# A change to a kernel

A Trainium2 kernel in raw Bass. Each change is traced through the code before it is run; then its result is given, and at the end why.

## The inputs

From the reference program:

~~~python
D_MODEL = 2048
BATCH = 1
SEQ = 256
DEPTH = 1
D_MIX = D_MODEL
SB_HEAD_DIM = 64
SB_WIDTH = D_MIX // 4
SB_HEADS = SB_WIDTH // SB_HEAD_DIM
SSM_WIDTH = D_MIX // 4
SSM_GROUP_CH = 16
SSM_GROUPS = SSM_WIDTH // SSM_GROUP_CH
SSM_STATE = 64
DIFF_WIDTH = D_MIX - SB_WIDTH - SSM_WIDTH
DIFF_HEAD_DIM = 64
DIFF_V_DIM = 2 * DIFF_HEAD_DIM
DIFF_HEADS = DIFF_WIDTH // DIFF_V_DIM
IN_COLS = 3 * SB_WIDTH + SSM_WIDTH + 3 * DIFF_WIDTH
N_GROUPS = 4
EXPERTS_PER_GROUP = 8
N_EXPERTS = N_GROUPS * EXPERTS_PER_GROUP
TOP_K_IN_GROUP = 2
D_EXPERT = D_MODEL // 4
Q_BLOCK = 128
EPS = 1e-6
kernel_name = 'hybrid_sb_s5_diffattn_hmoe'
~~~

The reference program's inputs, by name, type and shape:

~~~text
x: float32 [1, 256, 2048]
norm_mix_g: float32 [1, 2048]
w_in: float32 [1, 2048, 5120]
sb_norm_g: float32 [1, 512]
ssm_lam_re: float32 [1, 32, 64]
ssm_lam_im: float32 [1, 32, 64]
ssm_b_re: float32 [1, 32, 64, 16]
ssm_b_im: float32 [1, 32, 64, 16]
ssm_c_re: float32 [1, 32, 16, 64]
ssm_c_im: float32 [1, 32, 16, 64]
ssm_d: float32 [1, 32, 16]
ssm_log_dt: float32 [1, 32]
ssm_w_glu: float32 [1, 512, 512]
ssm_b_glu: float32 [1, 512]
ssm_norm_g: float32 [1, 512]
diff_lq1: float32 [1, 64]
diff_lk1: float32 [1, 64]
diff_lq2: float32 [1, 64]
diff_lk2: float32 [1, 64]
diff_subln_g: float32 [1, 128]
w_out: float32 [1, 2048, 2048]
norm_ffn_g: float32 [1, 2048]
router_group_w: float32 [1, 2048, 4]
router_group_b: float32 [1, 4]
router_expert_w: float32 [1, 4, 2048, 8]
router_expert_b: float32 [1, 4, 8]
expert_w1: float32 [1, 32, 2048, 512]
expert_w3: float32 [1, 32, 2048, 512]
expert_w2: float32 [1, 32, 512, 2048]
final_norm_g: float32 [2048]
~~~

## The kernel

This version passes the check below. Parts that the changes do not touch are left out, as marked.

~~~python
import concourse.bass as bass
from concourse import mybir
from contextlib import ExitStack
import math
D = 2048
T = 256
P = 128
TB = T // P
DC = D // P
SBW = D // 4
SBH = SBW // 64
SSW = D // 4
# ... lines 13 to 16 left out
NG, EPG = 4, 8
NE = NG * EPG
DE = D // 4
EC = DE // P
# ... lines 21 to 27 left out
SLOT = 64
QE = P // SLOT
ITERS = NE // QE
PASSES = T // SLOT
EXTRA = 8
# ... lines 33 to 36 left out
OUT_UNITS = [[(8 * half + c, o) for c in range(8)] for o, half in ((0, 0), (1, 0))]
# ... lines 38 to 54 left out
def build(nc, x, norm_mix_g, w_in, sb_norm_g, lam_re, lam_im, b_re, b_im, c_re, c_im, ssm_d, log_dt,
          w_glu, b_glu, ssm_norm_g, lq1, lk1, lq2, lk2, subln_g, w_out, norm_ffn_g,
          rg_w, rg_b, re_w, re_b, e_w1, e_w3, e_w2, final_g, out):
    F = mybir.dt.float32
    BF = mybir.dt.bfloat16
# ... lines 60 to 65 left out
    with ctx:
        def sb(name, shape, dt=F):
            return ctx.enter_context(nc.sbuf_tensor(name, shape, dt))
        def sem(name):
            return ctx.enter_context(nc.semaphore(name))
        ring4_at = -(-nc.sbuf_base // 32) * 32
        ring4 = sb("ring4", [P, 4 * UW])
        reg_e = sb("reg_e", [P, 2 * UW])
# ... lines 74 to 79 stand in the diff
        act_lo = nc.alloc_sbuf_tensor_at("act_lo", [P, DC, T], R, offset=ring4_at + 4 * 2 * UW)
# ... lines 81 to 87 stand in the diff
            return (j + 4) % SLOTS_B
        def used(n_, k):
            return n_ * 6 + SLOTS_B + k
        def unit(s):
            return slot(s).rearrange("p (c n) -> p c n", n=512)
        def unit2(s):
            return slot(s).rearrange("p (c n) -> p c n", n=D)
        def v3(ap, b):
            return ap.rearrange("p (a b) -> p a b", b=b)
        xt = v3(reg_x[:, :], D)
        h_T = v3(reg_y[:, :], T)
        yT = v3(reg_y[:, :], T)
        xn = v3(reg_y[:, :], D)
# ... lines 101 to 103 left out
        s_ab = [reg_d[:, i * 1024:(i + 1) * 1024].rearrange("p (k r t) -> p k r t", k=2, t=T) for i in range(2)]
        s_v = [v3(reg_d[:, 2048 + i * 512:2560 + i * 512], T) for i in range(2)]
        s_w = v3(reg_d[:, 3072:3584], T)
        s_df = [reg_d[:, 3584 + i * 1024:4608 + i * 1024].rearrange("p (k r t) -> p k r t", k=2, t=T) for i in range(2)]
        s_s = [v3(reg_d[:, 5632 + i * 512:6144 + i * 512], T) for i in range(2)]
# ... lines 109 to 132 left out
        ident = sb("ident", [P, P])
        ones = sb("ones", [P, P])
        tri_neg = sb("tri_neg", [P, P])
        ones_neg = sb("ones_neg", [P, P])
        ident_b = sb("ident_b", [P, P], BF)
# ... lines 138 to 140 left out
        smask_b = sb("smask_b", [P, P], BF)
        stack2 = sb("stack2", [P, SLOT])
        rowm = sb("rowm", [P, 4])
        cmask = sb("cmask", [P, 2])
        iota_i = reg_s[:, 3072:3072 + SLOT].bitcast(I32)
        iota_s = sb("iota_s", [P, SLOT])
        prow = sb("prow", [DC, 4, P])
        pcol = sb("pcol", [P, 64])
        g_mix, g_ffn = pcol[:, 0:16], pcol[:, 16:32]
# ... lines 150 to 152 left out
        sw = sb("sw", [P, 24, ST])
        scol = sw[:, 19:24, :]
        pw = sb("pw", [P, 4, ST])
        dt2 = sb("dt2", [ST, 2])
        ki = sb("ki", [P, ST], I32)
        crT = sb("crT", [P, 2, ST, 32])
        lamv = sb("lamv", [P, 4, 64])
        lam_s = sb("lam_s", [P, 8])
        rmsc = sb("rmsc", [P, 16])
# ... lines 162 to 167 stand in the diff
            return (pj[b], pj[2 + b], at[2 + b], pj[b])[o]
        ring_in = [sem(f"ring_in{i}") for i in range(SLOTS_B)]
        row_hi = sem("row_hi")
        row_lo = sem("row_lo")
# ... lines 172 to 174 left out
        slot_free = sem("slot_free")
        x_in = [sem(f"x_in{i}") for i in range(2)]
        lam_in = sem("lam_in")
        par_in = sem("par_in")
        c_in = sem("c_in")
        lq_in = sem("lq_in")
# ... lines 181 to 186 stand in the diff
        b_zero = sem("b_zero")
        gchain = sem("gchain")
        vchain = sem("vchain")
        achain = sem("achain")
# ... lines 191 to 245 left out
        hn_s = sem("hn_s")
        h_hi = sem("h_hi")
# ... lines 248 to 255 left out
        rt_e = sem("rt_e")
        rk_done = sem("rk_done")
        rk_ready = sem("rk_ready")
        e_sel = sem("e_sel")
# ... lines 260 to 273 stand in the diff
        f_rs = sem("f_rs")
        f_out = sem("f_out")
        f_st = sem("f_st")
        block = ctx.enter_context(nc.Block())
        hi = reg_t[:, 0:2048].bitcast(BF).rearrange("p (b d) -> p b d", d=D)
        mid = reg_t[:, 2048:4096].bitcast(BF).rearrange("p (b d) -> p b d", d=D)
        lo = reg_s[:, 0:2048].bitcast(BF).rearrange("p (b d) -> p b d", d=D)
        lg = v3(reg_s[:, 2048:2048 + 2 * 36], 36)
        sel = v3(reg_s[:, 2128:2128 + 2 * NE], NE)
        selb = reg_s[:, 2256:2256 + NE].bitcast(BF).rearrange("p (b e) -> p b e", e=NE)
        x_cnt = reg_s[:, 2192:2192 + NE]
        x_q = v3(reg_s[:, 2288:2288 + 2 * NE], NE)
        rtmp = reg_s[:, 2352:2352 + 256]
        posx = v3(reg_s[:, 2608:2608 + 2 * (NE + EXTRA)], NE + EXTRA)
        gatx = v3(reg_s[:, 2688:2688 + 2 * (NE + EXTRA)], NE + EXTRA)
        pos, gat = posx[:, :, 0:NE], gatx[:, :, 0:NE]
        x_n = reg_s[:, 2768:2768 + NE]
        x_c = reg_s[:, 2800:2800 + NE]
        x_e = reg_s[:, 2832:2832 + NE]
# ... lines 293 to 295 left out
        x_in_e = v3(reg_s[:, 2900:2900 + EXTRA * NE], NE)
        x_t = reg_s[:, 3156:3156 + 2 * EXTRA * NE].rearrange("p (b x e) -> p b x e", b=2, e=NE)
# ... lines 298 to 300 left out
        r_goh, r_xg, r_ex, r_desc = r_(128, NG), r_(136, 5), r_(146, 5), rtmp[:, 156:164]
        r_big = rtmp[:, 164:228].rearrange("p (b k e) -> p b k e", b=2, e=EPG)
        xeT = v3(reg_y[:, 0:2048], P)
        a1 = reg_y[:, 2048:2560]
# ... lines 305 to 327 stand in the diff
            for b in range(TB):
                sp.dma_start(xt[:, b, :], x_v[:, b, :]).then_inc(x_in[b], 16)
            sp.dma_start(spar[:, 0, :], lam_re.rearrange("l (j h) n -> (l j) (h n)", h=2)).then_inc(lam_in, 16)
            sp.dma_start(spar[:, 1, :], lam_im.rearrange("l (j h) n -> (l j) (h n)", h=2)).then_inc(lam_in, 16)
            sp.dma_start(dt2[:, :], log_dt.rearrange("l (j h) -> (l j) h", h=2)).then_inc(lam_in, 16)
            sp.dma_start(prow[:, 0, :], norm_mix_g.rearrange("l (c p) -> (l c) p", p=P)).then_inc(par_in, 16)
            sp.dma_start(prow[:, 1, :], norm_ffn_g.rearrange("l (c p) -> (l c) p", p=P)).then_inc(par_in, 16)
            for i, r in enumerate((sb_norm_g, ssm_norm_g, b_glu)):
                sp.dma_start(prow[4 * i:4 * i + 4, 2, :], r.rearrange("l (c p) -> (l c) p", p=P)).then_inc(par_in, 16)
            sp.dma_start(prow[12:16, 2, :], ssm_d.rearrange("l (q g) c -> (l q) (g c)", q=4)).then_inc(par_in, 16)
            sp.dma_start(prow[0:1, 3, :], subln_g).then_inc(par_in, 16)
            def later_parameters():
                for k, (cn, c) in enumerate(((cnat, c_re), (cnat2, c_im))):
                    cv = c.rearrange("l (q g) c n -> (l g c) q n", q=4)
                    for d in range(2):
                        sp.dma_start(cn[:, :, d, :], cv).then_inc(c_in, 16)
                for i, r in enumerate((lq1, lk1, lq2, lk2)):
                    sp.dma_start(lamv[:, i, :], r.broadcast_to([P, 64])).then_inc(lq_in, 16)
                for k in range(NG):
# ... lines 347 to 352 stand in the diff
                s = n % SLOTS_A
                if n < 2 * NB:
                    c0 = BLOCKS[n // 2][2]
                    src = w_in_u[:, 8 * (n % 2):8 * (n % 2) + 8, c0:c0 + 512]
                else:
                    (c0, o), (c1, o1) = OUT_UNITS[n - 2 * NB][0], OUT_UNITS[n - 2 * NB][-1]
                    src = w_out_u[:, c0:c1 + 1, 512 * o:512 * o1 + 512]
                if n >= SLOTS_A:
                    sp.wait_ge(row_lo, 8 * (n - SLOTS_A + 1))
                sp.dma_start(slot(s).rearrange("p (c n) -> p c n", n=src.shape[-1]), src).then_inc(ring_in[s], 16)
                if n == 1:
                    later_parameters()
                if n == 12:
                    sp.wait_ge(bu_done, ST)
                    for b in range(TB):
                        sp.dma_start(xt[:, b, :], x_v[:, b, :]).then_inc(x2_in, 16)
            def item(n_, e):
                for k in range(6):
                    s = slot_of(k)
                    sp.wait_ge(slot_free, n_ * 6 + k + 1)
                    w = (w1_v, w3_v, w2_v)[k // 2]
                    src = w[:, ds(e, 1), k % 2, :, :]
                    sp.dma_start(unit(s) if k < 4 else unit2(s), src.rearrange("p e c n -> p (e c) n")).then_inc(ring_in[s], 16)
            with sp.Fori(0, NE) as e:
                item(e, e)
            sp.wait_ge(rk_ready, 2)
            extra = sp.value_load(n_extra[0:1, 0:1], min_val=0, max_val=EXTRA - 1)
# ... lines 380 to 382 left out
            for k in range(2 * TB):
                sp.wait_ge(f_out, k + 1)
                w = slice(D // 2 * (k % 2), D // 2 * (k % 2) + D // 2)
                sp.dma_start(out_v[:, k // 2, w], xt[:, k // 2, w]).then_inc(f_st, 16)
            sp.wait_ge(f_st, 16 * 2 * TB)
        @block.gpsimd
        def _(g):
# ... lines 390 to 428 left out
            def lows(done):
                while row[0] < min(done + BUFS, ROWS):
# ... lines 431 to 433 left out
                    G.tensor_tensor(w_lo[:, i % BUFS, :], unit(u % SLOTS_A)[:, c, :], w_hi[:, i % BUFS, :], ALU.subtract).then_inc(row_lo, 1)
# ... lines 435 to 448 left out
            def h_rest(u):
                g.wait_ge(h_hi, u + 1)
                G.tensor_tensor(piece(hr1, u), piece(hn, u), piece(hi, u), ALU.subtract).then_inc(h_r1, 1)
            def h_low(u):
                g.wait_ge(h_mid, u + 1)
                G.tensor_tensor(piece(lo, u), piece(hr1, u), piece(mid, u), ALU.subtract).then_inc(h_lo, 1)
# ... lines 455 to 459 left out
        def _(a):
            A = nc.scalar
            cp = ACT.Copy
            half = D // 2
            a.wait_ge(x_in[0], 16)
            A.activation(xn[:, 0, :], xt[:, 0, :], ACT.Square, accum_out=rmsc[:, 0:1]).then_inc(xsum, 1)
            a.wait_ge(x_in[1], 16)
            A.activation(xn[:, 1, 0:half], xt[:, 1, 0:half], ACT.Square, accum_out=rmsc[:, 14:15]).then_inc(xsum, 1)
            a.wait_ge(rstd_s, 1)
            A.activation(rmsc[:, 4:6], rmsc[:, 2:4], ACT.Sqrt).then_inc(achain, 1)
            a.wait_ge(rstd_s, 2)
            for i in range(2):
                w = slice(half * i, half * i + half)
                A.activation(xn[:, 0, w], xt[:, 0, w], cp, scale=rmsc[:, 6:7]).then_inc(xnorm, 1)
            row = [0]
            def highs(done):
                while row[0] < min(done + BUFS, ROWS):
# ... lines 477 to 482 left out
                    A.activation(w_hi[:, i % BUFS, :], unit(u % SLOTS_A)[:, c, :], cp).then_inc(row_hi, 1)
# ... lines 484 to 493 left out
            def evac(n_):
# ... lines 495 to 497 left out
                for k in range(2):
                    src = pj[2 * (n_ % 2) + k]
# ... lines 500 to 546 left out
            A.activation(rstd_t, at[2][:, 0:T], ACT.Sqrt, scale=1.0 / SSW, bias=lam_s[:, 6:7]).then_inc(nrt, 1)
            for hp in range(SBH // 2):
# ... lines 549 to 556 left out
                A.activation(sp_e[:, :, :], sp_a[:, :, :], ACT.Exp, scale=-1.0).then_inc(z_abs, 2)
# ... lines 558 to 568 left out
                A.activation(yT[:, hp, :], at[2][:, 0:T], cp).then_inc(sbo_evac, 1)
# ... lines 570 to 578 left out
            A.activation(rstd_t, at[3][:, 0:T], ACT.Sqrt, scale=1.0 / SBW, bias=lam_s[:, 6:7]).then_inc(nrt, 1)
# ... lines 580 to 593 left out
            def df_copy(h):
                a.wait_ge(d_pv, h + 1)
                A.activation(yT[:, 8 + h, :], at[3][:, (h % 2) * T:(h % 2) * T + T], cp).then_inc(d_y, 1)
# ... lines 597 to 605 left out
            def y_high(k):
# ... lines 607 to 609 left out
                A.activation(act_hi[:, 4 * k:4 * k + 4, :], yT[:, 4 * k:4 * k + 4, :], cp).then_inc(y_hi, 1)
# ... lines 611 to 636 left out
            def h_squares(k):
                a.wait_ge(h_add, TB * (k + 1))
# ... lines 639 to 642 left out
            def h_evac(n_):
                a.wait_ge(tr_done, DC // 2 + n_ + 1)
                for k in range(2):
                    c = 2 * n_ + k
                    last = A.activation(h_T[:, c, :], pj[2 + n_ % 2][:, k * T:(k + 1) * T], cp, scale=g_ffn[:, c:c + 1])
# ... lines 648 to 662 left out
            h_squares(3)
            h_evac(6)
            a.wait_ge(h_rs, 1)
            A.activation(rmsc[:, 4:6], rmsc[:, 2:4], ACT.Sqrt).then_inc(achain, 1)
# ... lines 667 to 674 stand in the diff
            for u in range(4):
                h_high(u)
            for u in range(4):
                h_middle(u)
            a.wait_ge(rt_m, 1)
# ... lines 680 to 699 stand in the diff
            extra = a.value_load(n_extra[0:1, 0:1], min_val=0, max_val=EXTRA - 1)
            with a.If(extra > 0):
                with a.Fori(0, extra) as x_:
# ... lines 703 to 709 stand in the diff
                a.wait_ge(f_rs, 2 * b + 1)
                A.activation(rmsc[:, 4 + b:5 + b], rmsc[:, 2 + b:3 + b], ACT.Sqrt).then_inc(f_sq, 1)
        @block.vector
        def _(v):
# ... lines 714 to 720 left out
            def exp_rows(dst, src, k, f, t, kint):
                link(V.tensor_scalar(dst, src, -87.0, 88.0, ALU.max, ALU.min))
                src = dst
                link(V.tensor_scalar(t, src, 1.0 / math.log(2.0), MAGIC, ALU.mult, ALU.add))
                link(V.tensor_scalar(k, t, MAGIC, -126.0, ALU.subtract, ALU.max))
                link(V.tensor_scalar(k, k, 127.0, None, ALU.min))
                link(V.scalar_tensor_tensor(f, k, -0.693359375, src, ALU.mult, ALU.add))
# ... lines 728 to 735 left out
            half = D // 2
            V.scalar_tensor_tensor(xn[:, 1, half:], xt[:, 1, half:], 1.0, xt[:, 1, half:], ALU.mult, ALU.mult,
                                   accum_out=rmsc[:, 15:16]).then_inc(xsum, 1)
            v.wait_ge(xsum, 3)
            link(V.tensor_tensor(rmsc[:, 1:2], rmsc[:, 14:15], rmsc[:, 15:16], ALU.add))
            V.tensor_scalar(rmsc[:, 2:4], rmsc[:, 0:2], 1.0 / D, EPS, ALU.mult, ALU.add).then_inc(rstd_s, 1)
            v.wait_ge(achain, 1)
            V.reciprocal(rmsc[:, 6:8], rmsc[:, 4:6]).then_inc(rstd_s, 1)
            v.wait_ge(rstd_s, 2)
            for i in range(2):
                w = slice(half * i, half * i + half)
                V.tensor_scalar(xn[:, 1, w], xt[:, 1, w], rmsc[:, 7:8], None, ALU.mult).then_inc(xnorm_v, 1)
            v.wait_ge(lam_in, 16 * 3)
            V.tensor_copy(spar[:, 2, :].rearrange("p (h n) -> p h n", h=2),
                          dt2[:, :].unsqueeze(2).broadcast_to([ST, 2, 64])).then_inc(sp_done, 1)
# ... lines 751 to 844 left out
            def s_tile(j):
# ... lines 846 to 864 left out
                V.tensor_tensor(st[:, 1, :], df[:, 0, 1, :], df[:, 1, 0, :], ALU.subtract).then_inc(s_state, 1)
# ... lines 866 to 916 left out
            def df_diff(h):
# ... lines 918 to 926 left out
                V.scalar_tensor_tensor(df_a[:, P:3 * P], df_p1[:, 0:T], ri[:, 2:3], df_t[:, P:3 * P],
                                       ALU.mult, ALU.subtract).then_inc(d_a, 1)
# ... lines 929 to 937 left out
            def y_low(k):
                v.wait_ge(y_hi, k + 1)
                w = slice(4 * k, 4 * k + 4)
                V.tensor_tensor(act_lo[:, w, :], yT[:, w, :], act_hi[:, w, :], ALU.subtract).then_inc(y_lo, 1)
# ... lines 942 to 955 left out
            v.wait_ge(x2_in, 16 * TB)
            for k in range(4):
                v.wait_ge(row_used, rows_out((5, 5, 6, 8)[k]))
                for b in range(TB):
                    w = slice(512 * k, 512 * k + 512)
                    V.tensor_tensor(xt[:, b, w], out_bank(k, b)[:, :], xt[:, b, w], ALU.add).then_inc(h_add, 1)
            v.wait_ge(tr_done, DC)
# ... lines 963 to 968 left out
            V.tensor_scalar(rmsc[:, 2:4], rmsc[:, 8:10], 1.0 / D, EPS, ALU.mult, ALU.add).then_inc(h_rs, 1)
            link(V.tensor_scalar(r_desc, iota_s[:, 0:EPG], -1.0, float(EPG), ALU.mult, ALU.add))
            v.wait_ge(achain, 2)
            V.reciprocal(rmsc[:, 10:12], rmsc[:, 4:6]).then_inc(h_rs, 1)
# ... lines 973 to 998 left out
            V.tensor_tensor(r_xg[:, :, NG:NG + 1], r_m2, r_m1, ALU.subtract).then_inc(rt_m, 1)
# ... lines 1000 to 1007 left out
            V.tensor_scalar(pos, pos, 1.0, None, ALU.subtract).then_inc(rk_ready, 1)
            v.wait_ge(rk_ready, 1)
            def extra_items():
                link(V.tensor_scalar(x_n, x_cnt, float(SLOT), None, ALU.is_gt))
                for k in range(2, PASSES):
                    link(V.scalar_tensor_tensor(x_n, x_cnt, float(SLOT * k), x_n, ALU.is_gt, ALU.add))
                link(V.tensor_tensor_scan(x_e, ones[:, 0:NE], x_n, 0.0, ALU.mult, ALU.add))
                link(V.tensor_tensor(x_c, x_e, x_n, ALU.subtract))
                V.tensor_copy(n_extra, x_e[:, NE - 1:NE])
                o8, o9 = [P, EXTRA, NE], [P, TB, EXTRA, NE]
                c8, e8 = x_c.unsqueeze(1).broadcast_to(o8), x_e.unsqueeze(1).broadcast_to(o8)
                i8 = iota_s[:, 0:EXTRA].unsqueeze(2).broadcast_to(o8)
                V.tensor_tensor(x_in_e, i8, c8, ALU.is_ge)
                link(V.tensor_tensor(x_t[:, 1], i8, e8, ALU.is_lt))
                link(V.tensor_tensor(x_in_e, x_in_e, x_t[:, 1], ALU.mult))
                link(V.tensor_tensor(x_t[:, 0], x_in_e, iota_s[:, 0:NE].unsqueeze(1).broadcast_to(o8), ALU.mult))
                link(V.reduce_sum(x_id, x_t[:, 0], axis=AX))
                V.tensor_copy(ids, x_id)
                link(V.tensor_scalar(x_c, x_c, 1.0, float(SLOT), ALU.subtract, ALU.mult))
                link(V.tensor_tensor(x_q[:, :, :], pos, x_c.unsqueeze(1).broadcast_to([P, TB, NE]), ALU.add))
                x9 = x_in_e.unsqueeze(1).broadcast_to(o9)
                link(V.tensor_tensor(x_t, x9, x_q.unsqueeze(2).broadcast_to(o9), ALU.mult))
                link(V.reduce_sum(posx[:, :, NE:], x_t, axis=AX))
                V.scalar_tensor_tensor(posx[:, :, NE:], iota_s[:, 0:EXTRA].unsqueeze(1).broadcast_to([P, TB, EXTRA]), -float(SLOT),
                                       posx[:, :, NE:], ALU.mult, ALU.add)
                link(V.tensor_tensor(x_t, x9, gat.unsqueeze(2).broadcast_to(o9), ALU.mult))
# ... lines 1034 to 1040 stand in the diff
                    at_s = posx[:, b, ds(n0, nq)].unsqueeze(2).broadcast_to(ob3)
                    last = V.tensor_tensor(selS[:, b, 0:nq, :], at_s, iota_s[:, :].unsqueeze(1).broadcast_to(ob3), ALU.is_equal)
                last.then_inc(e_sel, 1)
            def select_weights(i_, n0, nq):
                ob3 = [P, nq, SLOT]
                v.wait_ge(e_sel, i_ + 1)
                for b in range(TB):
                    w = gatx[:, b, ds(n0, nq)].unsqueeze(2).broadcast_to(ob3)
                    last = V.tensor_tensor(selW[:, b, 0:nq, :], selS[:, b, 0:nq, :], w, ALU.mult)
                last.then_inc(e_selw, 1)
            select_slots(0, 0, QE)
            def h_low(u):
                v.wait_ge(h_mid, u + 1)
# ... lines 1054 to 1060 stand in the diff
            h_rest(3)
            h_low(2)
            def gates():
                v.wait_ge(rt_e, 1)
                ex2 = r_ex[:, :, NG:NG + 1]
                link(V.reduce_sum(r_gs, r_ex[:, :, 0:NG], axis=AX))
                link(V.scalar_tensor_tensor(r_dn, ex2, 1.0, r_gs, ALU.add, ALU.mult))
                link(V.reciprocal(r_w1, r_dn))
                link(V.tensor_tensor(r_w2, r_w1, ex2, ALU.mult))
                V.tensor_tensor(r_g8, r_e1, along(r_w1, EPG), ALU.mult)
# ... lines 1071 to 1118 stand in the diff
                link(V.reduce_sum(rmsc[:, 12 + b:13 + b], fin[:, 4 * b:4 * b + 4], axis=AX))
                V.tensor_scalar(rmsc[:, 2 + b:3 + b], rmsc[:, 12 + b:13 + b], 1.0 / D, EPS, ALU.mult, ALU.add).then_inc(f_rs, 1)
                v.wait_ge(f_sq, 2 * b + 2)
                V.reciprocal(rmsc[:, 6 + b:7 + b], rmsc[:, 4 + b:5 + b]).then_inc(f_rs, 1)
                v.wait_ge(f_rs, 2 * b + 2)
                for k in range(2):
                    w = slice(D // 2 * k, D // 2 * k + D // 2)
                    V.scalar_tensor_tensor(xt[:, b, w], xt[:, b, w], rmsc[:, 6 + b:7 + b], fg[:, w], ALU.mult, ALU.mult).then_inc(f_out, 1)
        @block.tensor
        def _(pe):
            M = nc.tensor.matmul
            TR = nc.tensor.transpose
            pe.wait_ge(cst, 1)
            for m in range(DC // 2):
# ... lines 1133 to 1142 left out
                if m == 1:
# ... lines 1144 to 1146 left out
                    TR(at[0][:, 48:49], prow[0:1, 3, :], ident[0:1, 0:1]).then_inc(pT_done, 1)
# ... lines 1148 to 1153 left out
            def b_transpose(n_):
# ... lines 1155 to 1159 left out
                TR(at[2 + n_ % 2][:, 0:P], bnat[:, k, 4 * q:4 * q + 4, :].rearrange("p a c -> p (a c)"), ident[:, :]).then_inc(bT_done, 1)
# ... lines 1161 to 1178 left out
            def project(part):
                n_ = part // 8
                kind = BLOCKS[n_][0]
                if part % 8 == 0:
                    if n_ >= 2:
                        pe.wait_ge(pj_evac, n_ - 1)
                    elif n_ == 0:
                        pe.wait_ge(tr_evac_v, DC // 2 - 2)
                banks = pj[2 * (n_ % 2):2 * (n_ % 2) + 2]
                for cc in (2 * (part % 8), 2 * (part % 8) + 1):
                    w = next_row()
                    if n_ == 0:
                        pe.wait_ge(tr_evac_v, cc // 2 + 1)
# ... lines 1192 to 1266 left out
            def df_scores(h):
# ... lines 1268 to 1278 left out
                M(at[1][:, :].rearrange("p (r k) -> p r k", r=2)[:, :, P:T], ident_b[:, :], mask_b[:, :, :],
                  start=False, stop=True, skip_group_check=True).then_inc(d_sc, 1)
# ... lines 1281 to 1287 left out
            def df_out(h):
# ... lines 1289 to 1295 left out
                M(o[:, P:T], dv[:, 1, h * P:(h + 1) * P], df_aT[:, T:T + P], start=False, stop=True,
                  skip_group_check=True).then_inc(d_pv, 1)
# ... lines 1298 to 1331 left out
            def out_rows(n_, which=range(8)):
                for i in which:
                    cc, o = OUT_UNITS[n_][i]
# ... lines 1335 to 1337 left out
                    pe.wait_ge(y_lo, cc // 4 + 1)
                    if n_ >= len(OUT_UNITS) - SLOTS_A and i == 7:
                        pe.sem_inc(slot_free, 1)
# ... lines 1341 to 1356 left out
            pe.sem_inc(slot_free, 2)
            def h_transpose(k):
                pe.wait_ge(h_add, TB * (k + 1))
                for m in (2 * k, 2 * k + 1):
                    if m >= 2:
                        pe.wait_ge(tr_evac, DC // 2 + m - 1)
# ... lines 1363 to 1367 left out
            def h_logits(k):
                pe.wait_ge(tr_evac, DC // 2 + 2 * k + 2)
# ... lines 1370 to 1388 left out
            pe.sem_inc(slot_free, 2)
# ... lines 1390 to 1393 left out
            M(at[1][:, 0:NE], before_b[:, :], selb[:, 0, :], start=True, stop=True)
            M(at[1][:, NE:2 * NE], before_b[:, :], selb[:, 1, :], start=True, stop=False)
            M(at[1][:, NE:2 * NE], ones_b[:, :], selb[:, 0, :], start=False, stop=True)
            M(at[2][:, 0:NE], ones_b[:, :], selb[:, 0, :], start=True, stop=False)
# ... lines 1398 to 1474 stand in the diff
        'router_expert_w', 'router_expert_b', 'expert_w1', 'expert_w3', 'expert_w2', 'final_norm_g']
_OUTS = [((1, T, D), 'float32')]
def kernel(**inputs):
    import numpy as _np
# ... lines 1479 to 1487 left out
    for i, (shape, dtype) in enumerate(_OUTS):
# ... lines 1489 to 1494 left out
~~~

## The check

Each version is built for the chip and then run in the instruction-level simulator with its race detector on. The run must end, and the outputs must be finite and agree with the reference within bounds. A version can fail by a data race, a semaphore race, a deadlock, NaN or inf, wrong values, a read of memory that it has not written, or a refusal by the build. The simulator fills memory that was never written with NaN and refuses most reads of bytes that still belong to an earlier tile.

## Change 1, to the kernel above

~~~diff
--- before.py
+++ after.py
@@ -74,6 +74,7 @@
         reg_x = sb("reg_x", [P, TB * D])
         reg_t_at = -(-nc.sbuf_base // 32) * 32
         reg_t = sb("reg_t", [P, DC * T])
+        reg_y_at = -(-nc.sbuf_base // 32) * 32
         reg_y = sb("reg_y", [P, DC * T])
         R = mybir.dt.float32r
         act_hi = nc.alloc_sbuf_tensor_at("act_hi", [P, DC, T], R, offset=reg_t_at)
@@ -81,7 +82,11 @@
         w_hi = nc.alloc_sbuf_tensor_at("w_hi", [P, BUFS, 512], R, offset=ring4_at + 4 * 3 * UW)
         w_lo = nc.alloc_sbuf_tensor_at("w_lo", [P, BUFS, 512], R, offset=ring4_at + 4 * (3 * UW + BUFS * 512))
         reg_s = sb("reg_s", [P, 4096])
+        reg_d_at = -(-nc.sbuf_base // 32) * 32
         reg_d = sb("reg_d", [P, 8192])
+        selT = nc.alloc_sbuf_tensor_at("selT", [P, T], R, offset=reg_y_at + 4 * 3584)
+        y_hi_t = nc.alloc_sbuf_tensor_at("y_hi_t", [P, D], R, offset=reg_d_at + 4 * 4096)
+        y_lo_t = nc.alloc_sbuf_tensor_at("y_lo_t", [P, D], R, offset=reg_d_at + 4 * 6144)
         def slot(s):
             return ring4[:, s * UW:(s + 1) * UW] if s < 4 else reg_e[:, (s - 4) * UW:(s - 3) * UW]
         def slot_of(j):
@@ -162,6 +167,8 @@
         dfc = sb("dfc", [P, 2, 16])
         rw = sb("rw", [P, DC, 4 + NE])
         rbias = sb("rbias", [P, 4 + NE])
+        g_rows = sb("g_rows", [P, DC])
+        g_slot = lamv[:, 3, 0:QE]
         psb = [ctx.enter_context(nc.psum_tensor(f"ps{i}", [P, 512], F)) for i in range(8)]
         pj, at = psb[0:4], psb[4:8]
         def out_bank(o, b):
@@ -181,6 +188,7 @@
         b_in = sem("b_in")
         glu_in = sem("glu_in")
         rw_in = sem("rw_in")
+        gr_in = sem("gr_in")
         x2_in = sem("x2_in")
         fg_in = sem("fg_in")
         cst = sem("cst")
@@ -260,14 +268,17 @@
         e_selw = sem("e_selw")
         e_gath = sem("e_gath")
         e_gev = sem("e_gev")
-        e_gt = sem("e_gt")
-        e_gtev = sem("e_gtev")
+        e_gs = sem("e_gs")
+        e_gsev = sem("e_gsev")
+        e_st = sem("e_st")
+        e_stev = sem("e_stev")
         e_a1 = sem("e_a1")
         e_a3 = sem("e_a3")
         e_hT = sem("e_hT")
         e_silu = sem("e_silu")
         e_h = sem("e_h")
-        e_yev = sem("e_yev")
+        e_yhi = sem("e_yhi")
+        e_ylo = sem("e_ylo")
         e_comb = sem("e_comb")
         e_acc = sem("e_acc")
         f_sq = sem("f_sq")
@@ -305,23 +316,23 @@
         a3 = reg_y[:, 2560:3072]
         hs = reg_y[:, 3072:3328]
         hT = v3(reg_y[:, 3328:3584], SLOT)
-        gT = reg_y[:, 3584:3840]
         selS = reg_y[:, 3840:3968].bitcast(BF).rearrange("p (b q s) -> p b q s", b=2, q=QE)
         selW = reg_s[:, 3840:4096].rearrange("p (b q s) -> p b q s", b=2, q=QE)
         hn = v3(reg_d[:, 0:4096], D)
         hr1 = v3(reg_d[:, 4096:8192], D)
         def piece(t, u):
-            return t[:, u % 2, D // 2 * (u // 2):D // 2 * (u // 2) + D // 2]
-        ye = reg_d[:, 4096:6144]
+            return t[:, u % 2, D // 2 * (u // 2):D // 2 * (u // 2) + D // 2].rearrange("p (c q) -> p c q", q=P)
+        def x_piece(u):
+            return xt[:, u % 2, :].rearrange("p (q c) -> p c q", c=DC)[:, 8 * (u // 2):8 * (u // 2) + 8, :]
         fg = reg_d[:, 0:2048]
-        junk = (reg_d[:, 2048:4096], reg_d[:, 6144:8192])
+        junk = (reg_d[:, 2048:4096], reg_y[:, 0:2048])
         fin = dfc[:, 0, 0:8]
         w_in_u = w_in.rearrange("l (c p) n -> p (l c) n", p=P)
         w_out_u = w_out.rearrange("l (c p) n -> p (l c) n", p=P)
         x_v = x.rearrange("o (b p) d -> p (o b) d", p=P)
         out_v = out.rearrange("o (b p) d -> p (o b) d", p=P)
-        w1_v = e_w1.rearrange("l e (h c p) n -> p (l e) h c n", h=2, p=P)
-        w3_v = e_w3.rearrange("l e (h c p) n -> p (l e) h c n", h=2, p=P)
+        w1_v = e_w1.rearrange("l e (p h c) n -> p (l e) h c n", h=2, p=P)
+        w3_v = e_w3.rearrange("l e (p h c) n -> p (l e) h c n", h=2, p=P)
         w2_v = e_w2.rearrange("l e (h c p) n -> p (l e) h c n", h=2, p=P)
         @block.sync
         def _(sp):
@@ -347,6 +358,7 @@
                     sp.dma_start(rw[:, :, NG + EPG * k:NG + EPG * (k + 1)],
                                  re_w[:, k].rearrange("l (c p) e -> p (l c) e", p=P)).then_inc(rw_in, 16)
                 sp.dma_start(rw[:, :, 0:NG], rg_w.rearrange("l (c p) e -> p (l c) e", p=P)).then_inc(rw_in, 16)
+                sp.dma_start(g_rows[:, :], norm_ffn_g.rearrange("l (p c) -> p (l c)", p=P)).then_inc(gr_in, 16)
                 sp.dma_start(rbias[:, 0:NG], rg_b.broadcast_to([P, NG])).then_inc(rw_in, 16)
                 sp.dma_start(rbias[:, NG:], re_b.rearrange("l g e -> l (g e)").broadcast_to([P, NE])).then_inc(rw_in, 16)
             for n in range(UNITS_A):
@@ -667,8 +679,8 @@
             a.wait_ge(h_rs, 2)
             def h_high(u):
                 if u < 2:
-                    A.activation(piece(hn, u), piece(xt, u), cp, scale=rmsc[:, 10 + u % 2:11 + u % 2]).then_inc(hn_s, 1)
-                A.activation(piece(hi, u), piece(xt, u), cp, scale=rmsc[:, 10 + u % 2:11 + u % 2]).then_inc(h_hi, 1)
+                    A.activation(piece(hn, u), x_piece(u), cp, scale=rmsc[:, 10 + u % 2:11 + u % 2]).then_inc(hn_s, 1)
+                A.activation(piece(hi, u), x_piece(u), cp, scale=rmsc[:, 10 + u % 2:11 + u % 2]).then_inc(h_hi, 1)
             def h_middle(u):
                 a.wait_ge(h_r1 if u < 2 else h_r1_v, u % 2 + 1)
                 A.activation(piece(mid, u), piece(hr1, u), cp).then_inc(h_mid, 1)
@@ -680,20 +692,26 @@
             A.activation(r_ex, r_xg, ACT.Exp).then_inc(rt_e, 1)
             a.wait_ge(h_r1, 2)
             a.dma_start(fg, final_g.unsqueeze(0).broadcast_to([P, D])).then_inc(fg_in, 16)
+            def a_silu(n_):
+                a.wait_ge(e_hT, n_ + 1)
+                a.wait_ge(e_h, n_ + 1)
+                A.activation(hs, psb[2][:, 0:256], ACT.Silu).then_inc(e_silu, 1)
+            def a_up(n_):
+                a.wait_ge(slot_free, used(n_, 2))
+                a.wait_ge(e_hT, n_ + 1)
+                A.activation(a1, psb[0][:, :], cp).then_inc(e_a1, 1)
+            def a_down(i_, n_, q):
+                a.wait_ge(slot_free, used(n_, 6))
+                a.wait_ge(e_comb, i_ * 8 + 1)
+                for k in range(4):
+                    A.activation(y_hi_t[64 * q:64 * q + 64, 512 * k:512 * k + 512],
+                                 psb[3 + k // 2][64 * (k % 2):64 * (k % 2) + 64, :], cp).then_inc(e_yhi, 1)
             def a_items(i_, n0, nq):
                 for q in range(nq):
-                    n_ = n0 + q
-                    a.wait_ge(slot_free, used(n_, 2))
-                    a.wait_ge(e_hT, n_ + 1)
-                    A.activation(a1, psb[0][:, :], cp).then_inc(e_a1, 1)
-                    a.wait_ge(e_hT, n_ + 2)
-                    a.wait_ge(e_h, n_ + 1)
-                    A.activation(hs, psb[2][:, 0:256], ACT.Silu).then_inc(e_silu, 1)
-                    a.wait_ge(slot_free, used(n_, 6))
-                    a.wait_ge(e_comb, i_ * 8 + 1)
-                    for b in range(2):
-                        last = A.activation(ye[64 * q:64 * q + 64, 512 * b:512 * b + 512], psb[3][64 * b:64 * b + 64, :], cp)
-                    last.then_inc(e_yev, 1)
+                    a_up(n0 + q)
+                    a.wait_ge(e_hT, n0 + q + 2)
+                    a_silu(n0 + q)
+                    a_down(i_, n0 + q, q)
             with a.Fori(0, ITERS) as it:
                 a_items(it, it * QE, QE)
             a.wait_ge(rk_ready, 2)
@@ -703,7 +721,7 @@
                     a_items(x_ + ITERS, x_ + NE, 1)
             for b in range(TB):
                 for c in range(4):
-                    a.wait_ge(e_acc, (extra + (ITERS - 1)) * 8 + 4 * b + c + 1)
+                    a.wait_ge(e_acc, (extra + (ITERS - 1)) * 8 + 4 * b + c + 2)
                     w = slice(512 * c, 512 * c + 512)
                     last = A.activation(junk[b][:, w], xt[:, b, w], ACT.Square, accum_out=fin[:, 4 * b + c:4 * b + c + 1])
                 last.then_inc(f_sq, 1)
@@ -1034,7 +1052,9 @@
                 V.reduce_sum(gatx[:, :, NE:], x_t, axis=AX).then_inc(rk_ready, 1)
                 v.wait_ge(rk_ready, 2)
             v.sem_inc(e_h, 1)
-            gfb = g_ffn.unsqueeze(2).broadcast_to([P, DC, P])
+            v.sem_inc(e_acc, 1)
+            v.wait_ge(gr_in, 16)
+            gfb = g_rows[:, :].unsqueeze(2).broadcast_to([P, DC, P])
             def select_slots(i_, n0, nq):
                 ob3 = [P, nq, SLOT]
                 for b in range(TB):
@@ -1054,7 +1074,7 @@
                 V.tensor_tensor(piece(lo, u), piece(hr1, u), piece(mid, u), ALU.subtract).then_inc(h_lo_v, 1)
             def h_rest(u):
                 v.wait_ge(h_hi, u + 1)
-                V.scalar_tensor_tensor(piece(hr1, u), piece(xt, u), rmsc[:, 10 + u % 2:11 + u % 2], piece(hi, u),
+                V.scalar_tensor_tensor(piece(hr1, u), x_piece(u), rmsc[:, 10 + u % 2:11 + u % 2], piece(hi, u),
                                        ALU.mult, ALU.subtract).then_inc(h_r1_v, 1)
             h_rest(2)
             h_low(0)
@@ -1071,48 +1091,73 @@
                 link(V.tensor_tensor(r_t8, r_e2, along(r_w2, EPG), ALU.mult))
                 link(V.tensor_tensor(r_g8, r_g8, r_t8, ALU.add))
                 link(V.tensor_tensor(gat4, by_group(r_g8), g4, ALU.mult))
-            def v_items(i_, n0, nq, first=False):
-                ns = nq * SLOT
+            def v_gather(i_, ns):
                 for k in range(4):
                     v.wait_ge(e_gath, i_ * 4 + k + 1)
-                    V.tensor_tensor(xeT[:, 4 * k:4 * k + 4, 0:ns], v3(psb[4 + k % 2][:, :], P)[:, :, 0:ns],
+                    V.tensor_tensor(xeT[:, 4 * k:4 * k + 4, 0:ns], v3(psb[(0, 1, 5, 0)[k]][:, :], P)[:, :, 0:ns],
                                     gfb[:, 4 * k:4 * k + 4, 0:ns], ALU.mult).then_inc(e_gev, 1)
-                if first:
-                    gates()
-                    select_weights(0, 0, QE)
-                    extra_items()
-                for q in range(nq):
-                    n_ = n0 + q
-                    v.wait_ge(slot_free, used(n_, 4))
-                    v.wait_ge(e_hT, n_ + 1)
-                    V.tensor_copy(a3, psb[1][:, :]).then_inc(e_a3, 1)
-                    v.wait_ge(e_silu, n_ + 1)
-                    V.tensor_tensor(hT[:, :, :], v3(psb[2][:, 256:512], SLOT), v3(hs, SLOT), ALU.mult).then_inc(e_h, 1)
-                    if q == 0:
-                        v.wait_ge(e_gt, i_ + 1)
-                        V.tensor_copy(gT[0:ns, :], psb[6][0:ns, 0:256]).then_inc(e_gtev, 1)
-                        select_slots(i_ + 1, n0 + nq, nq)
-                        select_weights(i_ + 1, n0 + nq, nq)
-                    v.wait_ge(slot_free, used(n_, 6))
-                    v.wait_ge(e_comb, i_ * 8 + 1)
-                    for b in range(2):
-                        last = V.tensor_copy(ye[64 * q:64 * q + 64, 1024 + 512 * b:1536 + 512 * b],
-                                             psb[4][64 * b:64 * b + 64, :])
-                    last.then_inc(e_yev, 1)
-                for k in range(8):
+            def v_gates(i_):
+                v.wait_ge(e_gs, i_ + 1)
+                V.tensor_copy(g_slot, psb[7][:, 0:QE]).then_inc(e_gsev, 1)
+                v.wait_ge(e_gsev, i_ + 1)
+            def v_up(n_, q):
+                v.wait_ge(slot_free, used(n_, 4))
+                v.wait_ge(e_hT, n_ + 1)
+                V.tensor_scalar(a3, psb[1][:, :], g_slot[:, q:q + 1], None, ALU.mult).then_inc(e_a3, 1)
+            def v_hidden(n_):
+                v.wait_ge(e_silu, n_ + 1)
+                V.tensor_tensor(hT[:, :, :], v3(psb[2][:, 256:512], SLOT), v3(hs, SLOT), ALU.mult).then_inc(e_h, 1)
+            def v_down(n_, q):
+                for k in range(4):
+                    v.wait_ge(e_yhi, n_ * 4 + k + 1)
+                    w = slice(512 * k, 512 * k + 512)
+                    last = V.tensor_tensor(y_lo_t[64 * q:64 * q + 64, w], psb[3 + k // 2][64 * (k % 2):64 * (k % 2) + 64, :],
+                                           y_hi_t[64 * q:64 * q + 64, w], ALU.subtract)
+                last.then_inc(e_ylo, 1)
+            def v_add(i_, ks):
+                for k in ks:
                     b, c = k // 4, k % 4
                     v.wait_ge(e_comb, i_ * 8 + k + 2)
                     w = slice(512 * c, 512 * c + 512)
                     V.tensor_tensor(xt[:, b, w], psb[6 + k % 2][:, :], xt[:, b, w], ALU.add).then_inc(e_acc, 1)
+            def v_select(i_, n1, nq):
+                v.wait_ge(e_st, i_ + 1)
+                V.tensor_copy(selT[:, :], psb[5][:, 0:T]).then_inc(e_stev, 1)
+                select_slots(i_ + 1, n1, nq)
+                select_weights(i_ + 1, n1, nq)
+            def v_items(i_, n0, nq, first=False):
+                if first:
+                    v_gather(0, P)
+                    gates()
+                    select_weights(0, 0, QE)
+                    extra_items()
+                    v_gates(0)
+                else:
+                    v_add(i_ - 1, (0, 1, 2, 3))
+                v_up(n0, 0)
+                if not first:
+                    v_add(i_ - 1, (4, 5))
+                v_hidden(n0)
+                if not first:
+                    v_add(i_ - 1, (6, 7))
+                v_select(i_, n0 + nq, nq)
+                v_down(n0, 0)
+                if nq == 2:
+                    v_up(n0 + 1, 1)
+                    v_hidden(n0 + 1)
+                v_gather(i_ + 1, nq * SLOT)
+                v_gates(i_ + 1)
+                if nq == 2:
+                    v_down(n0 + 1, 1)
             v_items(0, 0, QE, first=True)
             with v.Fori(1, ITERS) as it:
                 v_items(it, it * QE, QE)
+            V.memset(selS[:, :, 1, :], 0.0)
             extra = v.value_load(n_extra[0:1, 0:1], min_val=0, max_val=EXTRA - 1)
-            v.wait_ge(e_comb, ITERS * 8 + 1)
-            V.memset(gT[SLOT:, :], 0.0)
             with v.If(extra > 0):
                 with v.Fori(0, extra) as x_:
                     v_items(x_ + ITERS, x_ + NE, 1)
+            v_add(extra + (ITERS - 1), range(8))
             v.wait_ge(fg_in, 16)
             for b in range(TB):
                 v.wait_ge(f_sq, 2 * b + 1)
@@ -1398,77 +1443,121 @@
             M(at[2][:, 0:NE], ones_b[:, :], selb[:, 1, :], start=False, stop=True).then_inc(rk_done, 1)
             pe.sem_inc(e_hT, 1)
             pe.sem_inc(e_comb, 1)
-            pe.sem_inc(e_yev, 1)
             def landed(n_, k):
                 s = slot_of(k)
                 base = 16 * (UNITS_A // SLOTS_A) if s < SLOTS_A else 0
                 pe.wait_ge(ring_in[s], n_ * 16 + base + 16)
                 return s
-            def pe_items(i_, n0, nq):
-                ns = nq * SLOT
+            def gather(i_, ns, first=False):
                 pe.wait_ge(e_sel, i_ + 1)
                 for c in range(DC):
-                    if c % 8 == 0:
+                    bank = (0, 1, 5, 0)[c // 4]
+                    if first and c % 8 == 0:
                         pe.wait_ge(h_lo, c // 8 + 1)
                         pe.wait_ge(h_lo_v, c // 8 + 1)
-                    if c % 4 == 0 and c >= 8:
-                        pe.wait_ge(e_gev, i_ * 4 + c // 4 - 1)
+                    if c == 12:
+                        pe.wait_ge(e_gev, i_ * 4 + 1)
                     k = 0
                     for part in (hi, mid, lo):
                         for b in range(TB):
-                            last = M(psb[4 + (c // 4) % 2][:, (c % 4) * P:(c % 4) * P + ns], part[:, b, c * P:(c + 1) * P],
-                                     selS[:, b, 0:nq, :].rearrange("p q s -> p (q s)"), start=k == 0, stop=k == 5)
+                            last = M(psb[bank][:, (c % 4) * P:(c % 4) * P + ns], part[:, b, c * P:(c + 1) * P],
+                                     selS[:, b, 0:ns // SLOT, :].rearrange("p q s -> p (q s)"), start=k == 0, stop=k == 5)
                             k += 1
                     if c % 4 == 3:
                         last.then_inc(e_gath, 1)
+            def gates(i_, nq):
+                pe.wait_ge(e_selw, i_ + 1)
+                for q in range(nq):
+                    for b in range(TB):
+                        for k in range(2):
+                            last = M(psb[7][64 * k:64 * k + 64, q:q + 1], selW[:, b, q, :], ones[:, 0:1],
+                                     start=b == 0 and q == 0, stop=b == 1, skip_group_check=True)
+                last.then_inc(e_gs, 1)
+            def up(n_, q, m, halves):
+                for half in halves:
+                    s = landed(n_, 2 * m + half)
+                    for c in range(8):
+                        cc = 8 * half + c
+                        i = c % 2
+                        last = M(psb[m][64 * i:64 * i + 64, :], xeT[:, cc, 64 * q:64 * q + 64], unit(s)[:, c, :],
+                                 start=cc < 2, stop=cc >= DC - 2)
+                    last.then_inc(slot_free, 1)
+            def turn(n_):
+                for m, (ready, src) in enumerate(((e_a1, a1), (e_a3, a3))):
+                    pe.wait_ge(ready, n_ + 1)
+                    for f in range(EC):
+                        last = M(psb[2][:, 256 * m + 64 * f:256 * m + 64 * f + 64], src[:, f * P:(f + 1) * P], stack2[:, :],
+                                 start=True, stop=True)
+                last.then_inc(e_hT, 1)
+            def down(n_):
+                pe.wait_ge(e_h, n_ + 2)
+                for half in range(2):
+                    s = landed(n_, 4 + half)
+                    for f in range(2):
+                        for i in range(4):
+                            last = M(psb[3 + i // 2][64 * (i % 2):64 * (i % 2) + 64, :], hT[:, 2 * half + f, :],
+                                     unit2(s)[:, f, 512 * i:512 * i + 512],
+                                     start=half == 0 and f == 0, stop=half == 1 and f == 1)
+                    last.then_inc(slot_free, 1)
+            def combine(i_, ks):
+                for k in ks:
+                    b, c = k // 4, k % 4
+                    w = slice(512 * c, 512 * c + 512)
+                    if k >= 2:
+                        pe.wait_ge(e_acc, i_ * 8 + k)
+                    M(psb[6 + k % 2][:, :], selT[:, b * P:b * P + P], y_hi_t[:, w], start=True, stop=False)
+                    M(psb[6 + k % 2][:, :], selT[:, b * P:b * P + P], y_lo_t[:, w], start=False, stop=True).then_inc(e_comb, 1)
+            def slots_to_rows(i_):
                 pe.wait_ge(e_gev, i_ * 4 + 4)
-                for q in range(nq):
-                    n_ = n0 + q
-                    for m in range(2):
-                        for half in range(2):
-                            s = landed(n_, 2 * m + half)
-                            for c in range(8):
-                                cc = 8 * half + c
-                                i = c % 2
-                                last = M(psb[m][64 * i:64 * i + 64, :], xeT[:, cc, 64 * q:64 * q + 64], unit(s)[:, c, :],
-                                         start=cc < 2, stop=cc >= DC - 2)
-                            last.then_inc(slot_free, 1)
-                    for m, (ready, src) in enumerate(((e_a1, a1), (e_a3, a3))):
-                        pe.wait_ge(ready, n_ + 1)
-                        for f in range(EC):
-                            last = M(psb[2][:, 256 * m + 64 * f:256 * m + 64 * f + 64], src[:, f * P:(f + 1) * P], stack2[:, :],
-                                     start=True, stop=True)
-                    last.then_inc(e_hT, 1)
-                    if q == 0:
-                        pe.wait_ge(e_selw, i_ + 1)
-                        for b in range(TB):
-                            last = TR(psb[6][:, b * P:b * P + P], selW[:, b, :, :].rearrange("p q s -> p (q s)"), ident[:, :])
-                        last.then_inc(e_gt, 1)
-                    pe.wait_ge(e_h, n_ + 2)
-                    pe.wait_ge(e_yev, n_ * 2 + 1)
-                    for half in range(2):
-                        s = landed(n_, 4 + half)
-                        for f in range(2):
-                            for i in range(4):
-                                last = M(psb[3 + i // 2][64 * (i % 2):64 * (i % 2) + 64, :], hT[:, 2 * half + f, :],
-                                         unit2(s)[:, f, 512 * i:512 * i + 512],
-                                         start=half == 0 and f == 0, stop=half == 1 and f == 1)
-                        last.then_inc(slot_free, 1)
-                pe.wait_ge(e_gtev, i_ + 1)
-                pe.wait_ge(e_yev, n0 * 2 + 2 * nq + 1)
-                for k in range(8):
-                    b, c = k // 4, k % 4
-                    if k >= 2:
-                        pe.wait_ge(e_acc, i_ * 8 + k - 1)
-                    M(psb[6 + k % 2][:, :], gT[:, b * P:b * P + P], ye[:, 512 * c:512 * c + 512],
-                      start=True, stop=True).then_inc(e_comb, 1)
-            with pe.Fori(0, ITERS) as it:
+                for b in range(TB):
+                    last = M(psb[5][:, b * P:b * P + P], selS[:, b, :, :].rearrange("p q s -> p (q s)"), ident_b[:, :],
+                             start=True, stop=True)
+                last.then_inc(e_st, 1)
+            def pe_items(i_, n0, nq, first=False):
+                pe.wait_ge(e_gev, i_ * 4 + 4)
+                up(n0, 0, 0, (0, 1))
+                if first:
+                    gates(0, QE)
+                else:
+                    pe.wait_ge(e_stev, i_)
+                    pe.wait_ge(e_ylo, n0)
+                    pe.wait_ge(e_gsev, i_ + 1)
+                    combine(i_ - 1, (0, 1))
+                up(n0, 0, 1, (0,))
+                if not first:
+                    combine(i_ - 1, (2, 3))
+                up(n0, 0, 1, (1,))
+                if not first:
+                    combine(i_ - 1, (4, 5))
+                turn(n0)
+                if not first:
+                    combine(i_ - 1, (6, 7))
+                slots_to_rows(i_)
+                down(n0)
+                if nq == 2:
+                    up(n0 + 1, 1, 0, (0, 1))
+                    up(n0 + 1, 1, 1, (0, 1))
+                    turn(n0 + 1)
+                pe.wait_ge(e_stev, i_ + 1)
+                gather(i_ + 1, nq * SLOT)
+                pe.wait_ge(e_acc, i_ * 8 + 1)
+                gates(i_ + 1, nq)
+                if nq == 2:
+                    pe.wait_ge(e_ylo, n0 + 1)
+                    down(n0 + 1)
+            gather(0, P, first=True)
+            pe_items(0, 0, QE, first=True)
+            with pe.Fori(1, ITERS) as it:
                 pe_items(it, it * QE, QE)
             pe.wait_ge(rk_ready, 2)
             extra = pe.value_load(n_extra[0:1, 0:1], min_val=0, max_val=EXTRA - 1)
             with pe.If(extra > 0):
                 with pe.Fori(0, extra) as x_:
                     pe_items(x_ + ITERS, x_ + NE, 1)
+            pe.wait_ge(e_stev, extra + ITERS)
+            pe.wait_ge(e_ylo, extra + NE)
+            pe.wait_ge(e_gsev, extra + (ITERS + 1))
+            combine(extra + (ITERS - 1), range(8))
 _INS = ['x', 'norm_mix_g', 'w_in', 'sb_norm_g', 'ssm_lam_re', 'ssm_lam_im', 'ssm_b_re', 'ssm_b_im', 'ssm_c_re',
         'ssm_c_im', 'ssm_d', 'ssm_log_dt', 'ssm_w_glu', 'ssm_b_glu', 'ssm_norm_g', 'diff_lq1', 'diff_lk1',
         'diff_lq2', 'diff_lk2', 'diff_subln_g', 'w_out', 'norm_ffn_g', 'router_group_w', 'router_group_b',
~~~

### Trace

1. The hunks, in order.
 - Allocation: `reg_y_at`, `reg_d_at`; float32r views `selT` (reg_y 3584..3840), `y_hi_t` (reg_d 4096..6144), `y_lo_t` (reg_d 6144..8192).
 - `g_rows` (64 bytes per partition); `g_slot` aliases `lamv[:, 3, 0:2]`.
 - Semaphores: three removed, seven added.
 - `gT` and `ye` removed; `piece` becomes 3-D, `x_piece` added; `junk[1]` moves to reg_y 0..2048; `w1_v` and `w3_v` become `(p h c)`.
 - SP: one load of `g_rows` on `gr_in`.
 - ACT: `h_high` reads `x_piece`; items split into `a_up`, `a_silu`, `a_down`; final wait on `e_acc` raised by one.
 - Vector: `e_acc` seeded with 1, gate applied in `v_up`, adds delayed one iteration, a memset of `selS[:, :, 1, :]`, a final `v_add`.
 - PE: gather one iteration ahead on banks 0, 1, 5, 0; gates in bank 7; selection transpose in bank 5; combine with two float32r matmuls, delayed; a final combine.

2. Does the feature order agree? `x_piece` puts feature q*16+c at column c*128+q of `hi`, `mid` and `lo`. The gather puts that column on output partition q, chunk c. `w1_v` maps p*16+h*8+c, with `cc = 8*half+c`, to the same feature, and `g_rows` is `(p c)`. The router uses `h_T`, still scaled by `g_ffn` in the old order. All agree.

3. Are the new views free? `hT` ends at 3584 and `selS` starts at 3840, so `selT` fits where `gT` was. `y_hi_t` and `y_lo_t` cover `hr1`. Its last readers raise `h_lo` and `h_lo_v`, the gather waits for 2 of each, and ACT's first write waits for `used(0, 6)` on PE afterwards. `g_slot` is written by `v_gates(0)` before `v_up(0, 0)`; the lambda code is left out, but its vectors load at the start.

4. Gates. For q=0, b=0 both 64-partition halves of bank 7 start. For q=1, b=0 `start` is false, and the skill's PSUM page says a matmul without first_mm overwrites where the bit is clear. The q=0 starts cleared the whole bank on those quadrants, so column 1 is overwritten, then b=1 accumulates. Both halves of `g_slot` hold the slot's gate, matching the two partial sums in bank 1, and `stack2` folds them. The gate falls on the linear branch only, so silu is unaffected.

5. Does combining by `selS` rather than `selW` admit foreign tokens? The gather already relies on `selS` choosing only real tokens. An extra has pos - 64(x-c+1), so a negative pos for an unselected token stays negative. With one token per slot, the sum of `selW` is its gate. `selS.T @ ident_b` in bank 5 is exactly slots by tokens.

6. Bank 5 and banks 0, 1. `slots_to_rows(i)` waits for `e_gev` 4i+4, so gather reads are finished. `gather(i+1)` waits for `e_stev` i+1, after the `selT` copy. Banks 0 and 1 are free because `turn(n0+1)` waited for `e_a1` and `e_a3`. The second use of bank 0, at c=12, waits for `e_gev` 4(i+1)+1, its first evacuation.

7. Counts on `e_acc` and `e_comb`, both seeded with 1. For iteration 1, `combine(0, ...)` at k=2 waits for 2, which is add 0; k=7 waits for 7, add 5. `v_add(0)` at k waits for k+2, the completion of combine k. At i=8, `gates(9)` waits for 65, all adds of item group 7, so bank 7 is free. The next combine into bank 7 follows `e_gsev` i+1. At the end with extra=0, ACT waits for 120+k+2, add k exactly.

8. y buffers. `a_down(i)` waits for `e_comb` 8i+1, all of combine(i-1). `v_down` waits for `e_yhi` 4n+k+1. PE's `combine(i-1)` waits for `e_ylo` n0. `down(n0)` follows that wait, and `down(n0+1)` waits for n0+1, so banks 3 and 4 are read out. `selT` is rewritten only after `e_st` i+1, which PE raises after combine(i-1, 7).

9. Do ACT and Vector collide in bank 3? ACT's k=1 read covers partitions 64..127 while Vector's k=0 read covers 0..63. The skill's PSUM page states that accesses in different quadrants of one bank run clean. Vector's k=1 read waits for ACT's k=1. The same holds for bank 4. Each subtraction has one PSUM and one SBUF input, so no two SBUF starts differ.

10. Can the new order lock? Iteration 1: PE does up m=0, combine 0, 1, one half of m=1, combine 2, 3 (needs adds 0, 1). Vector does adds 0..3, then `v_up`. PE does the last half, combine 4, 5 (adds 2, 3), then `turn`, which needs `v_up`. Vector adds 4, 5 and waits for silu. PE's combine 6, 7 needs adds 4, 5, already issued before `v_hidden`. `v_select` needs `e_st`, which PE issues before `down`. `gather(2)` needs `e_sel` 3 from `v_select(1)`, and at c=12 only Vector's first evacuation. `down(n0+1)` needs `e_ylo` n0+1, issued before. In iteration 0 `v_gates(0)` needs PE's gates, placed after up m=0 and dependent only on `e_selw` 1. No cycle.

11. Single buffers `xeT`, `hT`, `a1`, `selW`. `v_gather(i+1)` follows `gather(i+1)`, issued after both ups. `v_hidden(n0+1)` follows `turn(n0+1)`, after `down(n0)`. `a_up(n)` waits for `e_hT` n+1. `v_select(i)` rewrites `selW` after `v_gates(i)` saw PE finish. `a_silu` waits internally only for n+1, but `a_items` waits for n+2 just before.

12. Extras. Iteration 15 gathers group 16 with 128 slots from posx columns 32, 33. The memset follows `v_gather(16)`, so the gather has read `selS`. Is PE's later `slots_to_rows(16)` ordered after the memset? `e_gev` 68 and `e_ylo` 32 both precede it. Combine k=2 of group 15 waits for `e_acc` 122, raised by an add queued behind the memset on Vector's strict FIFO, so the read is ordered. Rows 64..127 of `selT` are then zero and meet finite old y rows. Gates for one item leave column 1 with old combine data, which is written and unused. The last index is 39 of 40.

13. Final stage. `junk[1]` overwrites `xeT` after PE's last up and Vector's last gather, through `e_acc`. Final waits `extra+16`, `extra+32`, `extra+17` match the increments of `e_stev`, `e_ylo`, `e_gsev`. `gr_in` has its own load and wait. The space total cannot be formed; growth is 64 bytes. The float32r operands are written through float32r views.

14. Weighing: no fault was found in the counts, banks, layouts or aliases. The riskiest access is PE's read of the zeroed half of `selS`, closed by `pe.wait_ge(e_acc, i_ * 8 + k)`; next is the shared bank 3, closed by quadrants. The forecast is that the version passes.

Verdict before the run: it passes the check (chance of passing: 81 in 100).

### Result

The version passed the check. It also gave the right result on a Trainium2 chip.

## Why change 1 passed

A near version failed with a data race:

~~~text
PsumBankConflict: PSUM bank conflict (core 0): DVE READ(ps7) and the earlier PE WRITE(ps7) both use PSUM bank 7, partitions 0-31, and nothing orders them: the earlier instruction is PE instruction #6386 and engine DVE is only synchronized with PE instructions through #6382.
Prior Instruction I-6936 :  PE Matmult out=[dt.float32@ps7_set:[[512, 128], [1, 512]]] in=[dt.float32r@y_lo_t_55_set+512:[[2048, 128], [1, 512]], dt.float32r@selT_53_set:[[256, 128], [1, 128]]] start_tensor_calc=False stop_tensor_calc=True tile_size=(128, 128) tile_position=(0, 0)  update:S[e_comb]++1
[cut]
~~~

From that version to this one:

~~~diff
--- before.py
+++ after.py
@@ -1557,4 +1557,5 @@
             pe.wait_ge(e_stev, extra + ITERS)
             pe.wait_ge(e_ylo, extra + NE)
+            pe.wait_ge(e_gsev, extra + (ITERS + 1))
             combine(extra + (ITERS - 1), range(8))
 _INS = ['x', 'norm_mix_g', 'w_in', 'sb_norm_g', 'ssm_lam_re', 'ssm_lam_im', 'ssm_b_re', 'ssm_b_im', 'ssm_c_re',
~~~

The tightest place is the last combine. `v_gates(i_ + 1)` reads `psb[7][:, 0:QE]`, and `combine` at k=1 writes `psb[7]` with no `e_acc` wait, since that wait applies only from k=2.

Three semaphores stand before the final combine. `e_stev` is raised before `v_gates`. In a two-item group `e_ylo` also covers the read, because `v_down(n0 + 1, 1)` follows `v_gates`. In an extra group (nq = 1) the only `v_down` comes before `v_gates`, so `e_ylo` at `extra + NE` says nothing about that read. Only `pe.wait_ge(e_gsev, extra + (ITERS + 1))` does. `v_gates(0)` raises the first count, and the last group, extra + 15, runs `v_gates(extra + 16)`, count extra + 17.

The near version lacks exactly that line. Its message names a PE write of `ps7` from `y_lo_t` at +512, the second matmul of k=1. Vector is synchronized through #6382, likely the last gates matmul, four before #6386: two matmuls each for k=0 and k=1. The Vector read is then likely `v_gates` after an extra item.

The skill's PSUM page gives the rule: two engines may not use one bank and quadrant at once. Inside the loops `pe.wait_ge(e_gsev, i_ + 1)` does the same job.

The trace in hindsight. The forecast was right. Step 7 orders the next combine into bank 7 after `e_gsev`, and step 13 recounts the final wait as `extra+17`; together these close the real risk. Neither says that `e_ylo` fails to cover the read after a one-item group, and step 14 ranks the `selS` memset and bank 3 as riskiest instead. Step 6 names `turn(n0+1)`, which exists only for two-item groups; in extras `turn(n0)` carries the same waits. Step 3 rested partly on left-out lambda code for the `lamv` alias, and step 13 could not form the space total; the clean build and run settle both for the tested input.

To carry over. When a combine is delayed past a loop whose last body can be shorter (one item instead of two), check that at least one semaphore waited for before the final write to a shared PSUM bank is raised by or after the last read of that bank in the short body too.
